# A change to a kernel

A Trainium2 kernel in raw Bass. Each change is traced through the code before it is run; then its result is given, and at the end why.

## The inputs

From the reference program:

~~~python
D_MODEL = 2048
BATCH = 1
SEQ = 256
DEPTH = 1
EPS = 1e-6
NSA_HEAD_DIM = 128
NSA_HEADS = D_MODEL // 256
NSA_KV_GROUPS = 2
NSA_HPG = NSA_HEADS // NSA_KV_GROUPS
NSA_WIDTH = NSA_HEADS * NSA_HEAD_DIM
NSA_KV_WIDTH = NSA_KV_GROUPS * NSA_HEAD_DIM
CMP_BLOCK = 32
CMP_STRIDE = 16
SLC_BLOCK = 64
SLC_TOPK = 16
WINDOW = 512
Q_BLOCK = 128
SEL_BIG = 1e6
RWKV_HEAD_DIM = 64
RWKV_HEADS = D_MODEL // 128
RWKV_WIDTH = RWKV_HEADS * RWKV_HEAD_DIM
W_RANK = 64
A_RANK = 64
G_RANK = 160
LNX_EPS = 64e-5
NSA_COLS = NSA_WIDTH + 6 * NSA_KV_WIDTH + 3 * NSA_HEADS
RWKV_COLS = 3 * RWKV_WIDTH + W_RANK + A_RANK + G_RANK
IN_COLS = NSA_COLS + RWKV_COLS
MIX_WIDTH = NSA_WIDTH + RWKV_WIDTH
MEM_TOKENS = 256
MEM_HEADS = 4
MEM_HEAD_DIM = D_MODEL // MEM_HEADS
N_GROUPS = 4
EXPERTS_PER_GROUP = 8
N_EXPERTS = N_GROUPS * EXPERTS_PER_GROUP
TOP_K_INNER = 2
EXPERT_FF = 256
kernel_name = "hymba_nsa_rwkv7_hiermoe_layer"
~~~

The reference program's inputs, by name, type and shape:

~~~text
x: float32 [1, 256, 2048]
mem: float32 [1, 256, 2048]
ln1_g: float32 [1, 2048]
w_in: float32 [1, 2048, 5944]
cmp_pos_k: float32 [1, 32, 128]
cmp_w1_k: float32 [1, 4096, 128]
cmp_w2_k: float32 [1, 128, 128]
cmp_pos_v: float32 [1, 32, 128]
cmp_w1_v: float32 [1, 4096, 128]
cmp_w2_v: float32 [1, 128, 128]
nsa_norm_g: float32 [1, 1024]
rwkv_mu: float32 [1, 3360]
rwkv_w0: float32 [1, 1024]
rwkv_w_up: float32 [1, 64, 1024]
rwkv_a0: float32 [1, 1024]
rwkv_a_up: float32 [1, 64, 1024]
rwkv_g_up: float32 [1, 160, 1024]
rwkv_k_k: float32 [1, 1024]
rwkv_k_a: float32 [1, 1024]
rwkv_r_k: float32 [1, 16, 64]
rwkv_lnx_g: float32 [1, 1024]
rwkv_lnx_b: float32 [1, 1024]
w_out: float32 [1, 2048, 2048]
ln_mem_g: float32 [1, 2048]
ln2_g: float32 [1, 2048]
wq_mem: float32 [1, 2048, 2048]
wk_mem: float32 [1, 2048, 2048]
wv_mem: float32 [1, 2048, 2048]
wo_mem: float32 [1, 2048, 2048]
ln3_g: float32 [1, 2048]
router_group_w: float32 [1, 2048, 4]
router_group_b: float32 [1, 4]
router_expert_w: float32 [1, 2048, 32]
router_expert_b: float32 [1, 32]
moe_w_gate: float32 [1, 32, 2048, 256]
moe_w_up: float32 [1, 32, 2048, 256]
moe_w_down: float32 [1, 32, 256, 2048]
lnf_g: float32 [2048]
~~~

## The kernel

This version passes the check below. Parts that the changes do not touch are left out, as marked.

~~~python
from contextlib import ExitStack
import concourse.bass as bass
from concourse import mybir
F32 = mybir.dt.float32
F32R = mybir.dt.float32r
I32 = mybir.dt.int32
ALU = mybir.AluOpType
ACT = mybir.ActivationFunctionType
AX = mybir.AxisListType
P = 128
T, D = 256, 2048
NT = T // P
NC = D // P
# ... lines 14 to 20 left out
CH = 64
NCH = T // CH
HEADS = (slice(0, CH), slice(CH, 2 * CH))
# ... lines 24 to 26 left out
MH, MHD = 4, 512
NGR, EPG, NE, FF = 4, 8, 32, 256
# ... lines 29 to 35 stand in the diff
NPW = 5
PW = 1024
BIG = -1e30
class Progress:
    def __init__(self, sem, steps):
        self.sem, self.steps, self.n = sem, list(steps), 0
        self.value = {k: i + 1 for i, k in enumerate(self.steps)}
        assert len(self.value) == len(self.steps)
    def at(self, key):
        return self.sem, self.value[key]
    def mark(self, key):
        assert self.steps[self.n] == key, (self.steps[self.n], key)
        self.n += 1
        return self.sem, 1
def decoder_layer(nc, x_in, mem, ln1_g, w_in, cmp_pos_k, cmp_w1_k, cmp_w2_k, cmp_pos_v, cmp_w1_v,
# ... lines 51 to 55 left out
    with ctx:
        def sem(name):
            return ctx.enter_context(nc.semaphore(name))
        ARENA = 52992
# ... lines 60 to 63 left out
        def over(name, at, *dims, dtype=F32R):
            return nc.alloc_sbuf_tensor_at(name, [P, *dims], dtype, offset=arena_base + 4 * at)
# ... lines 66 to 69 left out
            def take(self, *dims):
                n = 1
                for d in dims:
                    n *= d
                assert self.at + n <= self.end, (self.at, n, self.end)
                k = int(self.at >= FIXED)
                assert k or self.at + n <= FIXED
                v = arenas[k][:, self.at - k * FIXED:self.at + n - k * FIXED]
                self.at += n
                if len(dims) == 1:
                    return v
                names = "abcde"[:len(dims)]
                kw = {c: d for c, d in zip(names[1:], dims[1:])}
                return v.rearrange(f"p ({' '.join(names)}) -> p {' '.join(names)}", **kw)
        UN = NC * UC
        fixed = Region(0, FIXED)
        ring = fixed.take(RING, UN)
        hT_at = fixed.at
        hT = fixed.take(NC, T)
        concat_at = fixed.at
        concatT = fixed.take(NC, T)
        ident = fixed.take(P)
# ... lines 92 to 100 left out
        warm = fixed.take(2)
# ... lines 102 to 110 left out
        masks = r1.take(9, CH)
# ... lines 112 to 137 left out
        S = r1.take(2, 2, CH)
# ... lines 139 to 145 left out
        r1.at = piece_at[4] + 2 * PW
# ... lines 147 to 158 left out
        keep2 = r2.at
# ... lines 160 to 174 left out
        sums = r2.take(2, 4)
# ... lines 176 to 183 left out
        square_junk = over("square_junk", start + NC // 2 * T, NT, D, dtype=mybir.dt.bfloat16)
        assert start + NC * T <= nsa_end
        x = r3.take(NT, D)
        x_end = r3.at
# ... lines 188 to 191 left out
        oT = concatT
        qmT = over("memory_queries", start, NC, T, dtype=F32)
# ... lines 194 to 214 stand in the diff
        tTs = r5.take(2, P)
        G = over("slot_onehots", r5.at, NT, 4 * CAP, dtype=F32)
        r5.take(NT, 4 * CAP)
        Gt = over("scatter_onehots", entries_end, 2, NT, P)
        G_all = over("entry_onehots", entries_end, NT, 2 * T)
        slot_weight, half_factor, factor2 = r5.take(2), r5.take(2), r5.take(2)
# ... lines 221 to 226 left out
        def unit_of(p, kind, e):
            if kind == 2:
                return 6 * p + (6 if p < NPAIR - 1 else 4) + e
            return 6 * p - (2 if p else 0) + (4 if p and kind else 2 * kind) + e
        assert sorted(unit_of(p, k, e) for p in range(NPAIR) for k in range(3) for e in range(2)) == list(range(6 * NPAIR))
# ... lines 232 to 256 stand in the diff
        def slot(s):
            return ring[:, s, :]
# ... lines 259 to 266 left out
        bank = [ctx.enter_context(nc.psum_tensor(f"bank{i}", [P, 512], F32)) for i in range(8)]
# ... lines 268 to 304 left out
        NLU = D // UC
# ... lines 306 to 320 left out
        class Chain:
            def __init__(self, eng, s):
                self.eng, self.s, self.n = eng, s, 0
            def __call__(self, ins):
                self.n += 1
                ins.then_inc(self.s, 1)
                self.eng.wait_ge(self.s, self.n)
        TOKMAJOR = ("vs", "vw", "mv")
        act_proj = Progress(sem("act_projection_copied"), keys)
        pool_c = Progress(sem("pool_constants"), ["warm", "clear", "ident", "masks", "nsa", "moe"])
        pe_c = Progress(sem("pe_params"), ["prm", "gates"])
        dve_c = Progress(sem("dve_params"), ["prm", "mixm", "gds", "gates"])
        act_c = Progress(sem("act_params"), ["tm"])
        LV = range(1, 6)
        pe_rw = Progress(sem("pe_rwkv"), [
# ... lines 336 to 342 left out
        act_rw = Progress(sem("act_rwkv"), [
# ... lines 344 to 347 left out
        dve_rw = Progress(sem("dve_rwkv"), [
# ... lines 349 to 355 left out
        pool_rw = Progress(sem("pool_rwkv"), [
# ... lines 357 to 359 left out
        SUMMED = {"na": 16, "n2": 24, "n3": 32, "nf": 40}
        squared = sem("act_squared")
        NORMS = ("n1", "nm", "na", "n2", "n3")
        fills = {k: (4 if k == "na" else 8) for k in NORMS}
        act_n = Progress(sem("act_norm"), [k for n in NORMS + ("nf",) for k in ([("n1", q, tt) for tt in range(NT) for q in ("sq", "sqrt")]
                                               if n == "n1" else ([] if n in SUMMED else [(n, "sq")]) + [(n, "sqrt")])])
        dve_n = Progress(sem("dve_norm"), [k for n in NORMS for k in
# ... lines 367 to 373 left out
        act_h1 = Progress(sem("tokens_hi"), range(8))
        act_mh = Progress(sem("mem_hi"), range(8))
        dve_ml = Progress(sem("mem_lo"), range(8))
        pe_n = Progress(sem("pe_norm"), [(n, f) for n in NORMS for f in range(fills[n])])
        HT = [(h, tt) for h in range(NH) for tt in range(NT)]
        NHT = len(HT)
        pe_a = Progress(sem("pe_nsa"), ["h", "sum", "kv"] + [
# ... lines 381 to 383 left out
        dve_a = Progress(sem("dve_nsa"), ["cube", "gelu", "kcmp"] + [
            k for i in range(NHT) for k in (("m", i), ("p", i))])
        act_a = Progress(sem("act_nsa"), ["hcw", "hc", "th"] + [
# ... lines 387 to 389 left out
        pool_a = Progress(sem("pool_nsa"), ["blk"])
# ... lines 391 to 396 left out
        PAIRS = NLU // 2
        WC = 2 * UC
# ... lines 399 to 407 left out
        pe_m = Progress(sem("pe_mem"), [k for w, h in MEM_ORDER
                                        for k in ([(w, h, 0), (w, h, 1)] if w == "s" else [(w, h)])])
        dve_m = Progress(sem("dve_mem"), [k for h in range(MH) for k in
                                          [("m", h, 0), ("m", h, 1), ("p", h, 0), ("p", h, 1)]])
        act_m = Progress(sem("act_mem"), [k for w, h in MEM_ORDER
# ... lines 413 to 416 left out
            return bank[4 + 3 * (h % 2)]
# ... lines 418 to 424 stand in the diff
        onehot_g = sem("moe_slot_onehot")
        pe_hs, act_hs, dve_hs = sem("moe_gathered"), sem("moe_gathered_odd"), sem("moe_gathered_even")
        act_pair, dve_pair, pool_pair = sem("moe_first_pair_odd"), sem("moe_first_pair_even"), sem("moe_pair_copied")
# ... lines 428 to 432 left out
        over_full, over_done = sem("round_weights_full"), sem("round_pair_done")
# ... lines 434 to 488 left out
        def flat(ap):
            return ap.rearrange("p a b -> p (a b)")
        block = ctx.enter_context(nc.Block())
        @block.sync
        def _(sp):
# ... lines 494 to 505 left out
            sp.wait_ge(*pool_c.at("clear"))
# ... lines 507 to 547 left out
            def load_unit(expert, kind, i, full):
                if kind < 2:
                    for gu, src in enumerate((moe_w_gate, moe_w_up)):
                        w = src[0, bass.ds(expert, 1)].rearrange("e (p c) n -> p (e c) n", p=P)
                        sp.dma_start(gate_up_unit(i)[:, gu], w[:, kind * (NC // 2):kind * (NC // 2) + NC // 2, :])\
                            .then_inc(full, 16)
                else:
                    w = moe_w_down[0, bass.ds(expert, 1)].rearrange("e (c p) n -> p (e c) n", p=P)
                    for f in range(2):
                        sp.dma_start(down_unit(i)[:, f, :], w[:, f, :]).then_inc(full, 16)
# ... lines 558 to 560 left out
            for n, (_, w) in enumerate(LOOPS):
# ... lines 562 to 571 left out
                if n == 2:
# ... lines 573 to 575 left out
                    sp.dma_start(lnp, ln3_g[0].rearrange("(p c) -> p c", p=P)).then_inc(s_late, 16)
                    sp.dma_start(rw[:, :, 0:NGR], router_group_w[0].rearrange("(c p) n -> p c n", p=P)).then_inc(s_late, 16)
                    sp.dma_start(rw[:, :, NGR:], router_expert_w[0].rearrange("(c p) n -> p c n", p=P)).then_inc(s_late, 16)
                    sp.dma_start(rb[:, 0:NGR], router_group_b[0].partition_broadcast(P)).then_inc(s_late, 16)
                    sp.dma_start(rb[:, NGR:], router_expert_b[0].partition_broadcast(P)).then_inc(s_late, 16)
# ... lines 581 to 589 left out
            def pair_free(p, kind):
                u = unit_of(p, kind, 0)
                for e in range(2):
                    before = u + e - NSLOT
                    for q in range(NPAIR):
                        for k in range(3):
                            if before in (unit_of(q, k, 0), unit_of(q, k, 1)):
                                sp.wait_ge(*((pe_dq, 4 * q + 4) if k == 2 else (pe_gu, 2 * q + k + 1)))
# ... lines 598 to 603 left out
            load_expert(0, 1, 1)
            load_expert(1, 0, 0)
# ... lines 606 to 612 stand in the diff
                pair_free(p, 0)
# ... lines 614 to 620 stand in the diff
            with sp.If(nov > 0):
                with sp.Fori(0, ROUNDS - 1) as r:
                    with sp.Fori(0, NPAIR) as j:
                        v = r * NPAIR + j
# ... lines 625 to 631 stand in the diff
                sp.wait_ge(*dve_n.at(("nf", "out", f)))
                sp.dma_start(out[0, tt * P:tt * P + P, cs], x[:, tt, cs]).then_inc(s_out, 16)
            sp.wait_ge(s_out, 128)
        @block.tensor
        def _(pe):
# ... lines 637 to 639 left out
            def product(k):
# ... lines 641 to 662 left out
                if key[0] in TOKMAJOR:
                    if r == 0:
                        pe.matmul(b2(n % 2, 4), zer, bc(zer.unsqueeze(1), 4, P), start=True, stop=False)
                    half = k % 8 // 4
# ... lines 667 to 670 left out
                else:
                    half, c = divmod(r, NC)
# ... lines 673 to 701 left out
            for f in range(8):
# ... lines 703 to 705 left out
                if f == 1:
                    pe.wait_ge(s_prm, 16 * 18)
                    pe.wait_ge(*pool_c.at("ident"))
                    pe.transpose(bank[2][:, 0:P], tA[:, 0, 0:P], ident)
                    pe.transpose(bank[2][:, P:2 * P], tB[:, 0, 0:P], ident).then_inc(*pe_c.mark("prm"))
# ... lines 711 to 1060 left out
            for what, h in MEM_ORDER:
                if what == "s":
                    memory_scores(h)
                elif what == "t":
                    memory_transposes(h)
                else:
                    memory_values(h)
            looped_tokens(2, normed, (SRC_MEM + MH // 2, SRC_MEM + MH))
# ... lines 1069 to 1075 stand in the diff
                if f in (3, 5, 7):
                    logits(2 * f - 6)
# ... lines 1078 to 1090 stand in the diff
                for t in range(NT):
                    pe.matmul(at, ones, upto[:, t, :], start=t == 0, stop=False)
                if tt == 0:
                    pe.matmul(at, minus, routed[:, 1, :], start=False, stop=False)
                mm = pe.matmul(at, not_before, routed[:, tt, :], start=False, stop=True)
            mm.then_inc(*pe_r.mark("pos"))
            for src, at in ((routed, 0), (upto, 64)):
# ... lines 1098 to 1104 stand in the diff
                for tt in range(NT):
                    for part in range(2):
                        mm = pe.matmul(bank[gather_bank(c)][:, :], h3[:, c, part, tt, :], G_all[:, tt, :],
                                       start=tt + part == 0, stop=tt + part == 2)
                mm.then_inc(pe_hs, 1)
# ... lines 1110 to 1116 left out
            def pair_slots(p):
                if p == 0:
                    pe.wait_ge(*dve_r.at("weights"))
                if p % 2 == 0:
                    pe.wait_ge(onehot_g, p // 2 + 1)
                if p == 1:
                    pe.wait_ge(dve_gt, 1)
# ... lines 1124 to 1133 stand in the diff
                half = q // 2
                def place(e):
                    return unit_of(p, half, e) % NSLOT
                if q % 2 == 0:
                    for e in range(2):
                        pe.wait_ge(unit_full[place(e)], 32 * (unit_of(p, half, e) // NSLOT + 1))
# ... lines 1140 to 1149 stand in the diff
                for j in range(2):
                    mm = pe.transpose(bank[b][:, j * P:j * P + P], hid[:, j * P:j * P + P], ident)
                return mm
            def down_quarter(q, i):
                for f in range(2):
                    for e in range(2):
                        o = slice(e * CAP, e * CAP + CAP)
                        mm = pe.matmul(bank[4 + q][o, :], tTs[:, f, o], down_unit(i(e))[:, f, q * 512:q * 512 + 512],
                                       start=f == 0, stop=f == 1)
                return mm
# ... lines 1160 to 1162 left out
            def down(p):
                pe.wait_ge(act_tT, p + 1)
                for e in range(2):
                    u = unit_of(p, 2, e)
                    pe.wait_ge(unit_full[u % NSLOT], 32 * (u // NSLOT + 1))
                if p:
                    pe.wait_ge(dve_sc, 8 * p)
                for q in range(4):
                    down_quarter(q, lambda e: unit_of(p, 2, e) % NSLOT).then_inc(pe_dq, 1)
# ... lines 1172 to 1176 left out
            def scatter(p, q):
                for f in (2 * q, 2 * q + 1):
# ... lines 1179 to 1181 left out
                        pe.wait_ge(dve_sc, 8 * p + f - 3)
                    elif f < 2:
# ... lines 1184 to 1190 stand in the diff
                if p:
                    pair_slots(p)
                    hidden_transposes(p - 1)
# ... lines 1194 to 1199 stand in the diff
                    scatter(p - 1, 1)
                else:
# ... lines 1202 to 1211 left out
            with pe.If(nov > 0):
                with pe.Fori(0, ROUNDS - 1) as r:
                    with pe.Fori(0, NPAIR) as j:
                        v = r * NPAIR + j
                        pe.wait_ge(over_g, v * 2 + 2)
                        slots(0, lambda tt: round_weights[:, tt, :], 1, 0, 1, 2 * P).then_inc(over_gt, 1)
# ... lines 1218 to 1230 stand in the diff
                                pe.wait_ge(over_lo, v * 4 + f // 2 + 1)
                            if f >= 2:
# ... lines 1233 to 1235 left out
        def _(act):
            act_self_ = Chain(act, act_self)
            A = nc.scalar.activation
            def root(name):
                act.wait_ge(*dve_n.at((name, "var")))
                A(rms_s, rms_r, ACT.Sqrt).then_inc(*act_n.mark((name, "sqrt")))
# ... lines 1242 to 1274 left out
            act.wait_ge(*pool_c.at("warm"))
            ready(ACT.Sqrt, 0)
            for tt in range(NT):
# ... lines 1278 to 1281 left out
                A(rms_s[:, tt:tt + 1], rms_r[:, tt:tt + 1], ACT.Sqrt).then_inc(*act_n.mark(("n1", "sqrt", tt)))
# ... lines 1283 to 1292 left out
            def piece_rounded(p):
# ... lines 1294 to 1302 left out
                nc.scalar.copy(piece_half(p, 0), raw_piece(p)).then_inc(piece_hi, 1)
# ... lines 1304 to 1317 left out
            act.wait_ge(*pool_c.at("masks"))
# ... lines 1319 to 1323 left out
            A(gds[0:32, 1, :], z[0:32, 3, :], ACT.Tanh, scale=0.5).then_inc(*act_c.mark("tm"))
            for n in range(2, FIRST):
                gap()
            for g in range(NGRP):
# ... lines 1328 to 1364 left out
                for c in range(NCH):
                    act.wait_ge(*pe_rw.at(("Z", g, c)))
                    nc.scalar.copy(flat(Zs), bank[2][:, 0:P]).then_inc(*act_rw.mark(("Zs", g, c)))
# ... lines 1368 to 1372 left out
                nc.scalar.copy(flat(tA), bank[7][:, :]).then_inc(*act_rw.mark(("ys", g)))
# ... lines 1374 to 1376 left out
                A(small_v, small_v, ACT.Sqrt).then_inc(*act_rw.mark(("sq2", g)))
# ... lines 1378 to 1406 left out
            nc.scalar.copy(flat(hc), bank[2][:, P:P + 64]).then_inc(*act_a.mark("hc"))
# ... lines 1408 to 1418 left out
            for i in range(NHT + 2):
# ... lines 1420 to 1435 left out
                if 0 < i <= NHT:
# ... lines 1437 to 1443 left out
                    nc.scalar.copy(t_[0:NCMP, 4, :], bank[6][0:NCMP, 0:P]).then_inc(*act_a.mark(("t", i - 1)))
# ... lines 1445 to 1447 left out
                if i > 1:
                    h, tt = HT[i - 2]
                    act.wait_ge(*pe_a.at(("o", i - 2)))
                    nc.scalar.copy(ya[:, tt, h * P:h * P + P], bank[7][:, 0:P]).then_inc(*act_a.mark(("o", i - 2)))
                    act.wait_ge(*act_a.at(("o", i - 2)))
                    if i > 2:
                        act.wait_ge(squared, i - 2)
                    A(junk, ya[:, tt, h * P:h * P + P], ACT.Square, accum_out=rms_p[:, tt, h:h + 1])\
                        .then_inc(squared, 1)
                    gap2()
            def loop_half(s, h):
                nc.scalar.copy(lspl[2 * s + h][:, 0, :], slot(s)[:, h * HU:h * HU + HU]).then_inc(loop_hi, 1)
# ... lines 1460 to 1462 left out
                    loop_half(s, h)
# ... lines 1464 to 1470 stand in the diff
                    if out_copy or weights:
                        act.wait_ge(pe_loop, 2 * i + n * NLU + s + 1)
                    if out_copy:
                        for half in range(2):
                            ins = nc.scalar.copy(qmT[:, bass.ds(4 * i + 2 * s + half, 1), :],
# ... lines 1476 to 1493 left out
            def tokens_hi(i):
                for tt in range(NT):
                    ins = A(h3_part(0, tt, i), x_part(tt, i), ACT.Copy)
                ins.then_inc(*act_r.mark(("h3hi", i)))
# ... lines 1498 to 1507 left out
            for f in range(8):
                normed_hi("n2", f, c_ln2, lambda c: over_concat[:, c, :]).then_inc(src_hi, 1)
# ... lines 1510 to 1514 left out
            act.wait_ge(*dve_n.at(("n2", "factor")))
            for what, h in MEM_ORDER:
# ... lines 1517 to 1523 left out
                elif what == "t":
# ... lines 1525 to 1527 left out
                    nc.scalar.copy(flat(mpT[:, h % 2]), turned_bank(h)[:, :]).then_inc(*act_m.mark(("t", h)))
# ... lines 1529 to 1539 left out
            loop_stream(2, last=True)
            tokens_hi(PAIRS - 1)
            root("n3")
            ready(ACT.Exp, 3)
            act.wait_ge(*pe_r.at("flat"))
            nc.scalar.copy(lgT[0:36, :], bank[2][0:36, 0:T]).then_inc(*act_r.mark("flat"))
            act.wait_ge(*dve_r.at("gd"))
            A(ge, gd_, ACT.Exp).then_inc(*act_r.mark("ge"))
            act.wait_ge(*dve_r.at("m2"))
            A(e2, m2, ACT.Exp).then_inc(*act_r.mark("e2"))
            def gathered(q, first):
                for c in (4 * q + 1, 4 * q + 3):
                    act.wait_ge(pe_hs, c + 1)
                    A(hs[:, c, :], bank[gather_bank(c)][:, :], ACT.Copy, scale=lnp[:, c:c + 1]).then_inc(act_hs, 1)
# ... lines 1554 to 1560 stand in the diff
            def hidden(b):
                return nc.scalar.copy(tTs[:, :, :], b2(b, 4)[:, 0:2, :])
            def down_hi(q):
                return nc.scalar.copy(osp[q % 2][:, 0, :], bank[4 + q][:, :])
# ... lines 1565 to 1567 left out
            def down(p, q):
                act.wait_ge(pe_dq, 4 * p + q + 1)
# ... lines 1570 to 1572 left out
            act.wait_ge(*dve_r.at("base"))
            first = [act.value_load(base_i[0:1, e:e + 1], min_val=0, max_val=2 * T - CAP) for e in range(2)]
            for q in range(4):
                gathered(q, first)
            act.wait_ge(*dve_r.at("ovi"))
            nov = act.value_load(count_i[0:1, 0:1], min_val=0, max_val=1)
            for p in range(NPAIR):
# ... lines 1580 to 1584 left out
                act.wait_ge(pe_gu, 2 * p + 2)
# ... lines 1586 to 1590 left out
            with act.If(nov > 0):
# ... lines 1592 to 1605 left out
                act.wait_ge(over_done, (ROUNDS - 1) * NPAIR + 1)
                A(warmed[:, 0:2], warm, ACT.Sqrt)
            for f in range(8):
                q, tt = divmod(f, 2)
                act.wait_ge(dve_sc, 8 * (NPAIR - 1) + f + 1)
                A(final_junk[:, f, :], x[:, tt, q * 512:q * 512 + 512], ACT.Square,
                  accum_out=rms_p[:, tt, q:q + 1]).then_inc(squared, 1)
            root("nf")
        @block.vector
        def _(dve):
            link = Chain(dve, dve_self)
            V = nc.vector
            def rms_var(name, n):
                if name in SUMMED:
                    dve.wait_ge(squared, SUMMED[name])
# ... lines 1621 to 1649 left out
            dve.wait_ge(*pool_c.at("ident"))
            for tt in range(NT):
                r_, s_ = rms_r[:, tt:tt + 1], rms_s[:, tt:tt + 1]
                dve.wait_ge(*act_n.at(("n1", "sq", tt)))
                V.tensor_scalar(r_, s_, 1.0 / D, EPS, ALU.mult, ALU.add).then_inc(*dve_n.mark(("n1", "var", tt)))
# ... lines 1655 to 1734 left out
                V.tensor_tensor(tA, tD, tA, ALU.subtract).then_inc(*dve_rw.mark(("D", g)))
# ... lines 1736 to 1910 left out
            def tokens_lo(i):
                dve.wait_ge(*act_r.at(("h3hi", i)))
# ... lines 1913 to 1915 left out
            def loop_stream(n, residual=True, last=False):
                def step(i, s, weights):
                    if residual and s == 1:
                        for tt in range(NT):
                            if tt == 0:
                                dve.wait_ge(pe_first, i + PAIRS * (n // 2) + 1)
# ... lines 1922 to 1948 left out
            V.tensor_scalar(query_factor, rms_r, MHD ** -0.5, None, ALU.mult).then_inc(*dve_n.mark(("n2", "factor")))
            dve.wait_ge(*dve_n.at(("n2", "factor")))
# ... lines 1951 to 1979 left out
            for f in range(8):
                normed_out("n3", f, c_ln3)
                if f == 1:
                    rms_var("n3", D)
                if f == 3:
                    rms_factor("n3").then_inc(*dve_n.mark(("n3", "factor")))
# ... lines 1986 to 1991 stand in the diff
            def first_only(dst, eq, w):
# ... lines 1993 to 2001 left out
            TT(gd_, lg[:, :, 0:NGR], bc(rmax.unsqueeze(2), 2, NGR), ALU.subtract).then_inc(*dve_r.mark("gd"))
            dve.wait_ge(*dve_r.at("gd"))
# ... lines 2004 to 2006 left out
            TT(goh, goh, bc(rtop.unsqueeze(2), 2, NGR), ALU.is_equal).then_inc(*dve_r.mark("goh"))
            dve.wait_ge(*dve_r.at("goh"))
# ... lines 2009 to 2017 left out
            V.tensor_reduce(m2, d8, AX.X, ALU.max).then_inc(*dve_r.mark("m2"))
            dve.wait_ge(*dve_r.at("m2"))
# ... lines 2020 to 2026 left out
            V.tensor_tensor_scan(flat(upto), flat(by_tile), flat(routed), 0.0, ALU.mult, ALU.add)\
                .then_inc(*dve_r.mark("routed"))
            dve.wait_ge(*pe_r.at("pos"))
# ... lines 2030 to 2040 left out
            ins.then_inc(*dve_r.mark("all"))
# ... lines 2042 to 2047 left out
            dve.wait_ge(*pe_r.at("cnt"))
# ... lines 2049 to 2051 left out
            V.tensor_copy(base_i, base).then_inc(*dve_r.mark("base"))
            slot_numbers().then_inc(*dve_r.mark("posm"))
            link(V.tensor_reduce(osum[:, 0:1], bank[0][:, 0:NE], AX.X, ALU.max))
            link(V.tensor_scalar(osum[:, 1:2], osum[:, 0:1], float(CAP), None, ALU.is_gt))
            V.tensor_copy(count_i[:, 0:1], osum[:, 1:2]).then_inc(*dve_r.mark("ovi"))
            def expert_weights():
                dve.wait_ge(*act_r.at("ge"))
                link(V.tensor_reduce(pg, ge, AX.X, ALU.add))
                link(V.reciprocal(pg, pg))
                link(TT(pg, pg, factor2, ALU.mult))
                dve.wait_ge(*act_r.at("e2"))
                link(V.tensor_scalar(w1_, e2, 1.0, None, ALU.add))
                link(V.reciprocal(w1_, w1_))
                link(TT(w1_, w1_, pg, ALU.mult))
                link(TT(w2_, w1_, e2, ALU.mult))
                link(V.tensor_scalar(w1_, w1_, 0.5, None, ALU.mult))
                link(V.tensor_scalar(w2_, w2_, 0.5, None, ALU.mult))
                link(TT(c8, o1, bc(w1_.unsqueeze(2), 2, EPG), ALU.mult))
                link(TT(eq8, o2, bc(w2_.unsqueeze(2), 2, EPG), ALU.mult))
                link(TT(c8, c8, eq8, ALU.add))
                V.tensor_copy(comb[:, :, :, 0], bc(rms_r.unsqueeze(2), 2, NPAIR))
                for t in range(NT):
                    for e in range(2):
# ... lines 2075 to 2083 stand in the diff
                    dve.wait_ge(pe_hs, c + 1)
# ... lines 2085 to 2091 stand in the diff
                for e in range(2):
                    o = slice(e * CAP, e * CAP + CAP)
# ... lines 2094 to 2119 left out
                added(scatter_bank(f), f).then_inc(dve_sc, 1)
            dve.wait_ge(*dve_r.at("base"))
# ... lines 2122 to 2128 stand in the diff
                    down(p - 1, 0)
                    down(p - 1, 1)
# ... lines 2131 to 2146 left out
            with dve.If(nov > 0):
                V.tensor_copy(osum[:, 0:1], osum[:, 1:2]).then_inc(over_done, 1)
                with dve.Fori(0, ROUNDS - 1) as r:
                    V.tensor_scalar(edge, edge, float(CAP), None, ALU.add).then_inc(over_base, 1)
# ... lines 2151 to 2154 left out
                    TT(late_entry, entry, bc(edge.unsqueeze(1), 2, NE), ALU.is_gt).then_inc(over_base, 1)
                    dve.wait_ge(over_base, r * 5 + 3)
                    TT(posm, entry, bc(base.unsqueeze(1), 2, NE), ALU.subtract).then_inc(over_base, 1)
                    dve.wait_ge(over_base, r * 5 + 4)
                    TT(posm, posm, late_entry, ALU.mult).then_inc(over_base, 1)
                    with dve.Fori(0, NPAIR) as j:
# ... lines 2161 to 2163 left out
                        V.tensor_copy(round_weights, comb[:, :, bass.ds(j, 1), :].rearrange("p t o c -> p t (o c)"))
                        V.tensor_copy(round_pos, posm[:, :, bass.ds(j * 2, 2)]).then_inc(over_g, 1)
                        dve.wait_ge(over_g, v * 2 + 1)
                        for tt in range(NT):
# ... lines 2168 to 2175 stand in the diff
                        dve.wait_ge(over_th, v + 1)
                        hidden_1(0).then_inc(over_h1, 1)
# ... lines 2178 to 2196 left out
        def _(pool):
            link = Chain(pool, pool_self)
            G_ = nc.gpsimd
            def select(ap, op, base, pattern, ch, fill=0.0):
                return G_.affine_select(out=ap, in_=ap, compare_op=op, fill=fill, base=base, pattern=pattern,
                                        channel_multiplier=ch)
            G_.memset(warm, 0.0).then_inc(*pool_c.mark("warm"))
            G_.memset(tA[:, 0, 0:P], 0.0)
            G_.memset(tB[:, 0, 0:P], 0.0).then_inc(*pool_c.mark("clear"))
            link(G_.memset(ident, 0.0))
            link(select(ident, ALU.not_equal, 0, [[-1, P]], 1, fill=1.0))
            G_.memset(zraw, 0.0).then_inc(*pool_c.mark("ident"))
# ... lines 2209 to 2242 left out
            G_.tensor_copy(maskc[:, 0, 15:16], maskc[:, 0, 15:16]).then_inc(*pool_c.mark("masks"))
# ... lines 2244 to 2271 left out
            for tt in range(NT):
                link(G_.memset(biasw[:, tt, :], 0.0))
                link(select(biasw[:, tt, :], ALU.is_ge, tt * P, [[-1, T]], 1, fill=BIG))
            G_.tensor_copy(biasw[:, 0, 0:1], biasw[:, 0, 0:1]).then_inc(*pool_c.mark("nsa"))
            pool.wait_ge(pe_loop, NLT)
            iota = G_.iota
            link(iota(ioti[:, 0:8], [[-1, 8]], base=8, channel_multiplier=0))
            link(G_.tensor_copy(wtie, ioti[:, 0:8]))
            G_.memset(ones, 1.0)
            G_.memset(minus, -1.0)
            link(G_.memset(not_before, -1.0))
            link(select(not_before, ALU.is_ge, 0, [[-1, P]], 1))
            link(G_.memset(by_tile, 1.0))
# ... lines 2285 to 2304 stand in the diff
                        ins = G_.tensor_scalar(G[:, tt, e * CAP:e * CAP + CAP], iota_r, posm[:, tt, 4 * k + e:4 * k + e + 1],
                                               None, ALU.is_equal)
                ins.then_inc(onehot_g, 1)
# ... lines 2308 to 2313 stand in the diff
        "rwkv_k_a", "rwkv_r_k", "rwkv_lnx_g", "rwkv_lnx_b", "w_out", "ln_mem_g", "ln2_g", "wq_mem", "wk_mem",
        "wv_mem", "wo_mem", "ln3_g", "router_group_w", "router_group_b", "router_expert_w", "router_expert_b",
        "moe_w_gate", "moe_w_up", "moe_w_down", "lnf_g"]
_OUTS = [((1, T, D), "float32")]
# ... lines 2318 to 2328 left out
    for i, (shape, dtype) in enumerate(_OUTS):
# ... lines 2330 to 2335 left out
~~~

## The check

Each version is built for the chip and then run in the instruction-level simulator with its race detector on. The run must end, and the outputs must be finite and agree with the reference within bounds. A version can fail by a data race, a semaphore race, a deadlock, NaN or inf, wrong values, a read of memory that it has not written, or a refusal by the build. The simulator fills memory that was never written with NaN and refuses most reads of bytes that still belong to an earlier tile. The race detector takes semaphore waits and drains, with what follows from them, as order. Queue order serves between TensorE's matmuls and transposes, except in the row-tile case below; on another engine it does not order a compute instruction's write after an earlier compute instruction's read, whatever the distance. It also counts as data races, when nothing orders them, two engines on one PSUM bank and 32-partition quadrant, reads included; two matmuls from different row tiles of one tiling mode into one bank and quadrant; and two Pool instructions in which different Q7 cores both read or both write the same 16 partitions, the cores being counted from each operand's start partition. A wait on an engine's compute instruction covers its earlier compute instructions. Most reads of SBUF or PSUM bytes last written under another tensor's name are refused, padding included.

## Change 1, to the kernel above

~~~diff
--- before.py
+++ after.py
@@ -29,7 +29,7 @@
 CAP = 64
 NPAIR, NQUAD = NE // 2, NE // 4
 ROUNDS = T // CAP
-NSLOT = 7
+NSLOT = 8
 UC = 256
 RING = 4
 NPB = 6
@@ -194,21 +194,25 @@
         HU = UN // 2
         entries_end = start + NC * 2 * T
         assert entries_end + NT * 2 * T <= keep2 - UN
-        units_at = (keep2 - UN, 0, UN, 2 * UN, 3 * UN, concat_at, ARENA - UN)
+        units_at = (keep2 - UN, 0, UN, 2 * UN, 3 * UN, concat_at, ARENA - UN, hT_at)
         expert_unit = [over(f"expert_unit{i}", at, UN, dtype=F32)[:, :] for i, at in enumerate(units_at)]
         h3 = over("h3_by_chunk", start, NC, 2, NT, P)
         hs = over("entries_by_expert", start, NC, 2 * T, dtype=F32)
-        hs_pair = over("pair_entries", hT_at, 2, NC, P, dtype=F32)
         r5 = Region(x_end, ARENA - UN)
-        rw, rb, lnp = r5.take(NC, 36), r5.take(36), r5.take(NC)
+        lnp, rb = r5.take(NC), r5.take(36)
+        hs_pair = over("pair_entries", -(-r5.at // 8) * 8, NC, P, dtype=F32)
+        rw, iota_e, not_before = r5.take(NC, 36), r5.take(2 * T), r5.take(P)
+        ones, minus, lgT = r5.take(P), r5.take(P), r5.take(T)
+        by_tile, upto, lg = r5.take(2, NE), r5.take(2, NE), r5.take(2, 36)
+        rtmp = r5.take(2, NE)
+        first_entry, last_entry, entry_sum = r5.take(2), r5.take(2), r5.take(2)
+        r5.take(-(-(x_end + NC + 36) // 8) * 8 + NC * P - r5.at)
         r5.at = -(-r5.at // 8) * 8
         def take_over(name, *dims):
             v = over(name, r5.at, *dims)
             r5.take(*dims)
             return v
-        late_square_junk = [over(f"late_square_junk{i}", at, D, dtype=mybir.dt.bfloat16)
-                            for i, at in enumerate((entries_end, r5.at))]
-        assert r5.at + D // 2 <= ARENA - 2 * UN and entries_end + D // 2 <= keep2 - UN
+        late_square_junk = over("late_square_junk", entries_end, 2, NT, 512, dtype=mybir.dt.bfloat16)
         osp = [take_over(f"down_hi_lo_{i}", 2, 512) for i in range(2)]
         hid = r5.take(FF)
         thm = r5.take(FF)
@@ -232,25 +236,18 @@
         lspl = [over(f"loop_split{i}", at, 2, HU) for i, at in
                 enumerate((2 * UN, 3 * UN, ARENA - 2 * UN, ARENA - UN))]
         over_hT, over_concat = over("act_over_hT", hT_at, NC, T), over("act_over_concat", concat_at, NC, T)
-        lnf = expert_unit[6][:, 0:D]
+        lnf = expert_unit[unit_of(NPAIR - 1, 0, 0) % NSLOT][:, 0:D]
         final_junk = over("final_square_junk", start, 8, 512, dtype=mybir.dt.bfloat16)
-        iota_e = r5.take(2 * T)
-        iota_r = iota_e[:, 0:CAP]
-        not_before, ones, minus = r5.take(P), r5.take(P), r5.take(P)
-        by_tile, upto = r5.take(2, NE), r5.take(2, NE)
-        first_entry, last_entry, entry_sum = r5.take(2), r5.take(2), r5.take(2)
+        iota_r = r5.take(CAP)
         entry, late_entry = r5.take(2, NE), r5.take(2, NE)
         edge, base = r5.take(NE), r5.take(NE)
-        lg = r5.take(2, 36)
         gd_, ge, geq, goh = (r5.take(2, NGR) for _ in range(4))
         rmax, rtop, pg, m2, e2, w1_, w2_ = (r5.take(2) for _ in range(7))
         d8, eq8, o1, o2, c8 = (r5.take(2, EPG) for _ in range(5))
-        rtmp = r5.take(2, NE)
         comb = r5.take(2, NPAIR, 3)
         routed, posm = r5.take(2, NE), r5.take(2, NE)
         wtie = r5.take(EPG)
         osum = r5.take(2)
-        lgT = r5.take(T)
         ioti = small_i[:, 0:P]
         base_i = small_i[:, P // 2:P // 2 + NE]
         count_i = ctx.enter_context(nc.sbuf_tensor("visit_counts", [P, 4], I32))
@@ -418,7 +415,7 @@
         def output_banks(h):
             return (2, 3) if h % 2 else (5, 6)
         pe_r = Progress(sem("pe_router"), ["flat", "logits", "pos", "cnt"])
-        dve_r = Progress(sem("dve_router"), ["h3lo", "gd", "goh", "m2", "routed", "all", "base", "posm", "ovi", "weights"])
+        dve_r = Progress(sem("dve_router"), ["h3lo", "flat", "gd", "goh", "m2", "routed", "all", "base", "posm", "ovi", "weights"])
         act_r = Progress(sem("act_router"), [("h3hi", i) for i in range(NLU // 2)] + ["flat", "ge", "e2"])
         unit_full = [sem(f"expert_unit{i}_full") for i in range(NSLOT)]
         pe_gu, pe_dq = sem("moe_gate_up_half"), sem("moe_down_quarter")
@@ -606,7 +603,7 @@
             sp.wait_ge(pe_loop, NLT)
             load_expert(1, 0, 1)
             load_expert(0, 2, 0)
-            sp.wait_ge(pe_gu, 1)
+            sp.wait_ge(*pe_r.at("flat"))
             load_expert(0, 2, 1)
             pair_free(1, 1)
             for p in range(2, NPAIR):
@@ -614,7 +611,7 @@
                 pair_free(p - 1, 2)
                 pair_free(p, 1)
             pair_free(NPAIR - 1, 2)
-            sp.wait_ge(pe_dq, 4 * NPAIR - 4)
+            sp.wait_ge(pe_gu, 2 * NPAIR - 1)
             sp.dma_start(lnf, lnf_g.partition_broadcast(P)).then_inc(s_late, 16)
             sp.wait_ge(*dve_r.at("ovi"))
             nov = sp.value_load(count_i[0:1, 0:1], min_val=0, max_val=1)
@@ -625,7 +622,7 @@
                         sp.wait_ge(over_done, v + 1)
                         for kind in range(3):
                             for e in range(2):
-                                load_unit(j * 2 + e, kind, 2 * kind + e, over_full)
+                                load_unit(j * 2 + e, kind, 2 * kind + e + 1, over_full)
             for f in range(8):
                 tt, q = divmod(f, 4)
                 cs = slice(q * (D // 4), q * (D // 4) + D // 4)
@@ -1069,7 +1066,8 @@
             def logits(c0):
                 pe.wait_ge(*dve_n.at(("n3", "out", c0 // 2 + 1)))
                 for c in range(c0, c0 + 4):
-                    mm = pe.matmul(bank[2][0:36, 0:T], rw[:, c, :], hT[:, c, :], start=c == 0, stop=c == NC - 1)
+                    r = c % 2 * 64
+                    mm = pe.matmul(bank[2][r:r + 36, 0:T], rw[:, c, :], hT[:, c, :], start=c < 2, stop=c >= NC - 2)
                 return mm
             for f in range(8):
                 token_transpose("n3", f, 2 * NLU, lambda i: dve_n.at(("n3", "out", i)))
@@ -1078,13 +1076,17 @@
             logits(12).then_inc(*pe_r.mark("flat"))
             def keep_busy(n):
                 for i in range(n):
-                    pe.matmul(bank[7][:, 0:T], hT[:, i, 0:P], hT[:, i, :], start=True, stop=True)
-            keep_busy(1)
+                    pe.matmul(bank[7][:, 0:T], h3[:, i % NC, 0, 0, :], flat(h3[:, i % NC, 0]), start=True, stop=True)
+            pe.wait_ge(*act_r.at(("h3hi", PAIRS - 1)))
+            keep_busy(4)
             pe.wait_ge(*act_r.at("flat"))
+            pe.wait_ge(*dve_r.at("flat"))
             for tt in range(NT):
-                mm = pe.transpose(bank[3][:, tt * 64:tt * 64 + 36], lgT[0:36, tt * P:tt * P + P], ident[0:36, 0:36])
+                for r in (0, 64):
+                    mm = pe.matmul(bank[3][:, tt * 64:tt * 64 + 36], lgT[r:r + 36, tt * P:tt * P + P],
+                                   ident[r:r + 36, r:r + 36], start=r == 0, stop=r == 64)
             mm.then_inc(*pe_r.mark("logits"))
-            keep_busy(10)
+            keep_busy(32)
             pe.wait_ge(*dve_r.at("routed"))
             for tt in range(NT):
                 at = bank[3][:, 64 * tt:64 * tt + NE]
@@ -1098,7 +1100,7 @@
                 for tt in range(NT):
                     mm = pe.matmul(bank[0][:, at:at + NE], ones, src[:, tt, :], start=tt == 0, stop=tt == 1)
             mm.then_inc(*pe_r.mark("cnt"))
-            keep_busy(8)
+            keep_busy(14)
             def gather(c):
                 if c >= 4:
                     pe.wait_ge(act_hs if c % 2 else dve_hs, (c - 4) // 2 + 1)
@@ -1124,10 +1126,10 @@
                 elif p:
                     pe.wait_ge(dve_sc, 8 * (p - 1))
                 slots(p % 2 * P, lambda tt: comb[:, tt, p, :], 2, 0, 3, 0).then_inc(pe_gt, 1)
-            def gate_up_chunk(b, c, k, i):
+            def gate_up_chunk(b, c, i):
                 for e in range(2):
                     o = slice(e * CAP, e * CAP + CAP)
-                    mm = pe.matmul(bank[b][o, :].rearrange("p (g n) -> p g n", g=2), hs_pair[:, k, c, o],
+                    mm = pe.matmul(bank[b][o, :].rearrange("p (g n) -> p g n", g=2), hs_pair[:, c, o],
                                    gate_up_unit(i(e))[:, :, c % (NC // 2), :], start=c == 0, stop=c == NC - 1)
                 return mm
             def gate_up(p, q):
@@ -1140,10 +1142,10 @@
                 if p == 0:
                     pe.wait_ge(act_pair, q + 1)
                     pe.wait_ge(dve_pair, q + 1)
-                else:
-                    pe.wait_ge(pool_pair, p)
+                elif q % 2 == 0:
+                    pe.wait_ge(pool_pair, 2 * p + half - 1)
                 for c in range(4 * q, 4 * q + 4):
-                    mm = gate_up_chunk(p % 2, c, p % 2, place)
+                    mm = gate_up_chunk(p % 2, c, place)
                 if q % 2:
                     mm.then_inc(pe_gu, 1)
             def hidden_turned(b):
@@ -1184,7 +1186,7 @@
                         pe.wait_ge(dve_gt, min(p + 2, NPAIR))
                     scattered(scatter_bank(f), f, q, p % 2).then_inc(pe_sc, 1)
             pe.wait_ge(*dve_r.at("all"))
-            for c in range(NC):
+            for c in range(8):
                 gather(c)
             for p in range(NPAIR):
                 gate_up(p, 0)
@@ -1194,6 +1196,9 @@
                 gate_up(p, 1)
                 if p:
                     down(p - 1)
+                else:
+                    for c in range(8, NC):
+                        gather(c)
                 gate_up(p, 2)
                 if p:
                     scatter(p - 1, 0)
@@ -1218,13 +1223,13 @@
                         pe.wait_ge(over_full, v * 192 + 192)
                         pe.wait_ge(over_copied, v + 1)
                         for c in range(NC):
-                            mm = gate_up_chunk(0, c, 0, lambda e: 2 * (c // (NC // 2)) + e)
+                            mm = gate_up_chunk(0, c, lambda e: 2 * (c // (NC // 2)) + e + 1)
                         mm.then_inc(over_gu, 1)
                         pe.wait_ge(over_hid, v + 1)
                         hidden_turned(0).then_inc(over_tr, 1)
                         pe.wait_ge(over_tT, v + 1)
                         for q in range(4):
-                            mm = down_quarter(q, lambda e: 4 + e)
+                            mm = down_quarter(q, lambda e: 5 + e)
                         mm.then_inc(over_down, 1)
                         for f in range(8):
                             if f % 2 == 0:
@@ -1464,7 +1469,9 @@
             def squares(i, n):
                 for tt in range(NT):
                     act.wait_ge(out_loop, n * NLU + tt + 3 + 2 * i)
-                    A(late_square_junk[tt][:, i * WC:i * WC + WC] if n else square_junk[:, tt, bass.ds(i * WC, WC)], x[:, tt, bass.ds(i * WC, WC)], ACT.Square,
+                    if n and i >= 2:
+                        act.wait_ge(squared, SUMMED["n2"] + NT * (i - 2) + tt + 1)
+                    A(late_square_junk[:, i % 2, tt, :] if n else square_junk[:, tt, bass.ds(i * WC, WC)], x[:, tt, bass.ds(i * WC, WC)], ACT.Square,
                       accum_out=rms_p[:, tt, bass.ds(i, 1)]).then_inc(squared, 1)
             def loop_stream(n, out_copy=False, last=False, square_last=True):
                 def step(i, s, weights):
@@ -1554,7 +1561,7 @@
                 act.wait_ge(act_hs, 2 * q + 2)
                 o = slice(4 * q + 1, 4 * q + 4, 2)
                 for e in range(2):
-                    ins = nc.scalar.copy(hs_pair[:, 0, o, e * CAP:e * CAP + CAP], hs[:, o, bass.ds(first[e], CAP)])
+                    ins = nc.scalar.copy(hs_pair[:, o, e * CAP:e * CAP + CAP], hs[:, o, bass.ds(first[e], CAP)])
                 ins.then_inc(act_pair, 1)
             def tanh(b):
                 return A(thm, bank[b][:, 0:FF], ACT.Tanh, scale=half_factor[:, b:b + 1])
@@ -1986,6 +1993,8 @@
                     dve.wait_ge(*dve_n.at(("n3", "factor")))
                     V.tensor_tensor(factor2, rms_r, rms_r, ALU.mult)
                     tokens_lo(PAIRS - 1).then_inc(*dve_r.mark("h3lo"))
+            dve.wait_ge(*pe_r.at("flat"))
+            V.tensor_copy(lgT[64:100, :], bank[2][64:100, 0:T]).then_inc(*dve_r.mark("flat"))
             dve.wait_ge(*pool_c.at("moe"))
             dve.wait_ge(*pe_r.at("logits"))
             TT = V.tensor_tensor
@@ -2075,9 +2084,9 @@
                         ins = TT(comb[:, t, :, 1 + e].rearrange("p (g j) -> p g j", g=NGR), bc(goh[:, t].unsqueeze(2), NGR, EPG // 2),
                                  bc(c8[:, t].rearrange("p (j e) -> p e j", e=2)[:, e].unsqueeze(1), NGR, EPG // 2), ALU.mult)
                 ins.then_inc(*dve_r.mark("weights"))
-            def pair_copied(k, o, first):
+            def pair_copied(o, first):
                 for e in range(2):
-                    ins = V.tensor_copy(hs_pair[:, k, o, e * CAP:e * CAP + CAP], hs[:, o, bass.ds(first[e], CAP)])
+                    ins = V.tensor_copy(hs_pair[:, o, e * CAP:e * CAP + CAP], hs[:, o, bass.ds(first[e], CAP)])
                 return ins
             def gathered(q, first):
                 for c in (4 * q, 4 * q + 2):
@@ -2085,7 +2094,7 @@
                     V.tensor_scalar(hs[:, c, :], bank[gather_bank(c)][:, :], lnp[:, c:c + 1], None, ALU.mult)\
                         .then_inc(dve_hs, 1)
                 dve.wait_ge(dve_hs, 2 * q + 2)
-                pair_copied(0, slice(4 * q, 4 * q + 3, 2), first).then_inc(dve_pair, 1)
+                pair_copied(slice(4 * q, 4 * q + 3, 2), first).then_inc(dve_pair, 1)
             def slots(turned, at, b, c0, into):
                 V.tensor_copy(Gt[:, into, :, :], bank[turned][:, at:at + 2 * P].rearrange("p (a b) -> p a b", a=2))
                 V.tensor_scalar(half_factor[:, into:into + 1], bank[b][:, c0:c0 + 1], 0.5, None, ALU.mult)
@@ -2122,7 +2131,8 @@
             first = [dve.value_load(base_i[0:1, e:e + 1], min_val=0, max_val=2 * T - CAP) for e in range(2)]
             for q in range(4):
                 gathered(q, first)
-            expert_weights()
+                if q == 1:
+                    expert_weights()
             for p in range(NPAIR):
                 pair_slots(p)
                 if p:
@@ -2168,8 +2178,8 @@
                             ins = TT(G[:, tt, 0:P].rearrange("p (e s) -> p e s", s=CAP), bc(iota_r.unsqueeze(1), 2, CAP),
                                      bc(round_pos[:, tt, :].unsqueeze(2), 2, CAP), ALU.is_equal)
                         ins.then_inc(over_g, 1)
-                        pair_copied(0, slice(0, NC), [dve.value_load(base_i[0:1, bass.ds(j * 2 + e, 1)], min_val=0,
-                                                                     max_val=2 * T - CAP) for e in range(2)])\
+                        pair_copied(slice(0, NC), [dve.value_load(base_i[0:1, bass.ds(j * 2 + e, 1)], min_val=0,
+                                                                  max_val=2 * T - CAP) for e in range(2)])\
                             .then_inc(over_copied, 1)
                         dve.wait_ge(over_gt, v + 1)
                         slots(1, 0, 1, 2 * P, 0).then_inc(over_slots, 1)
@@ -2285,20 +2295,22 @@
             G_.memset(by_tile[:, 1, 0:1], 0.0)
             link(iota(ioti, [[1, P]], base=1, channel_multiplier=0))
             link(G_.tensor_copy(iota_e[:, 0:P], ioti))
+            G_.tensor_copy(iota_r, ioti[:, 0:CAP])
             for k in range(1, 2 * T // P):
                 ins = G_.tensor_scalar(iota_e[:, k * P:k * P + P], iota_e[:, 0:P], float(k * P), None, ALU.add)
             ins.then_inc(*pool_c.mark("moe"))
             def copied_pair(p):
-                if p > 1:
-                    pool.wait_ge(pe_gu, 2 * p - 2)
-                for e in range(2):
-                    at = pool.value_load(base_i[0:1, 2 * p + e:2 * p + e + 1], min_val=0, max_val=2 * T - CAP)
-                    ins = G_.tensor_copy(hs_pair[:, p % 2, :, e * CAP:e * CAP + CAP], hs[:, :, bass.ds(at, CAP)])
-                ins.then_inc(pool_pair, 1)
+                first = [pool.value_load(base_i[0:1, 2 * p + e:2 * p + e + 1], min_val=0, max_val=2 * T - CAP)
+                         for e in range(2)]
+                for half in range(2):
+                    pool.wait_ge(pe_gu, 2 * p + half - 1)
+                    o = slice(NC // 2 * half, NC // 2 * half + NC // 2)
+                    for e in range(2):
+                        ins = G_.tensor_copy(hs_pair[:, o, e * CAP:e * CAP + CAP], hs[:, o, bass.ds(first[e], CAP)])
+                    ins.then_inc(pool_pair, 1)
             pool.wait_ge(*dve_r.at("posm"))
             for k in range(NQUAD):
                 if k:
-                    copied_pair(2 * k)
                     pool.wait_ge(pe_gt, 2 * k)
                 for tt in range(NT):
                     for e in range(4):
@@ -2308,6 +2320,8 @@
                 if k == 0:
                     pool.wait_ge(act_hs, NC // 2)
                     pool.wait_ge(dve_hs, NC // 2)
+                else:
+                    copied_pair(2 * k)
                 copied_pair(2 * k + 1)
 _INS = ["x", "mem", "ln1_g", "w_in", "cmp_pos_k", "cmp_w1_k", "cmp_w2_k", "cmp_pos_v", "cmp_w1_v", "cmp_w2_v",
         "nsa_norm_g", "rwkv_mu", "rwkv_w0", "rwkv_w_up", "rwkv_a0", "rwkv_a_up", "rwkv_g_up", "rwkv_k_k",
~~~

### Trace

**Step 1. Hunks in order.**
- `NSLOT` 7→8. `units_at` gains `hT_at`.
- `hs_pair` loses its pair dimension and moves over `rw, iota_e, not_before, ones, minus, lgT, by_tile, upto, lg, rtmp` and the three `*_entry`/`entry_sum` fields. `late_square_junk` becomes one tensor with two alternating buffers.
- `lnf` moves to the slot of unit 88. `iota_r` becomes its own 64 words.
- `dve_r` gains `"flat"`.
- SP: waits `pe_r` flat before `load_expert(0, 2, 1)`, `pe_gu` 31 before `lnf`, and round loads use units 1..6.
- PE: logits split into output partitions 0:36 and 64:100 of bank 2. `keep_busy` reads `h3`. The logits turn becomes two matmuls per tile into bank 3. `gate_up` waits on half pairs. Gathers split 8+8. Round indices shift by 1.
- ACT: squares wait on `squared`, and `hs_pair` indexing changes.
- DVE: copies `lgT[64:100]`, and `expert_weights` moves after q==1.
- Pool: writes `iota_r`, and `copied_pair` goes in halves.

**Step 2. Eight slots.** Does every unit map to a safe slot? Units 0..3 are pair 0 kinds 0 and 1, units 4,5 are (1,0), and 6,7 are (0,2). Unit 7 is `unit_of(0, 2, 1)`, in slot 7 over hT. Its load waits `pe_r.at("flat")`, which `logits(12)` marks after the last read of hT by `rw[:, c, :], hT[:, c, :]`. `keep_busy` no longer reads hT. Both extents are NC*256 = 4096 words. Middle: (2,0) = units 10,11, before 2,3 = (0,1), so `pair_free` waits `pe_gu` 2. Last: units 94,95 land in slots 6,7. `lnf` takes 88 % 8 = slot 0, whose last reader is half 0 of pair 15; that increment makes `pe_gu` 31 = 2*16-1. The rounds load 1..6, so `lnf` survives, and PE reads `2*(c//8)+e+1` = 1..4 and `5+e`, matching SP's `2*kind+e+1`.

**Step 3. Single hs_pair.** Can Pool overwrite a half still being read? For p=1, half 0 waits `pe_gu` 1 (pair 0, chunks 0..7 read), writes, and raises `pool_pair` to 1; PE at q=0 waits 2+0-1 = 1. Half 1 waits 2 and raises 2, and q=2 waits 2. For p=15 the waits are 29 and 30, and PE waits 29 and 30. Pool's k order: `copied_pair(2)` follows `pe_gt` ≥ 2, which pair_slots(1) supplies in an earlier pair. No cycle appears.

**Step 4. The overlay.** Sizes are 576+512+128+128+128+256+64+64+72+64+6 = 1998 ≤ 2048, with the start rounded up, so the remaining `take` is non-negative. First writers of `hs_pair` are ACT and DVE after `"base"`. `rw` ended at `flat`, `lg` precedes `m2`, and `ones` and `upto` end at `cnt`, which DVE waited for before base. `slot_numbers()` comes after base; its body is left out, so whether it reads an overlaid field is not visible. No printed line shows that it does.

**Step 5. Squares.** n3 squares count from 24. At i=2, tt=0 the wait is 24+0+0+1 = 25, the write from i=0, tt=0; at i=3, tt=1 it is 24+2+1+1 = 28, from i=1, tt=1. Correct. The buffer is 2*2*512 bf16 = 1024 words, the earlier D//2.

**Step 6. Gathers split.** `gate_up(0, 1)` needs `act_pair` 2, hence c = 4..7, and PE has issued 0..7. The second eight come before `gate_up(0, 2)`. ACT's `gathered(2)` waits `pe_hs` 10, which PE then supplies. `expert_weights` needs `ge` and `e2`, issued earlier by ACT. `gather_bank` is left out; no conflict with bank 0 is shown.

**Step 7. Logits, bank 2.** Two accumulations are open at once: `r = c % 2 * 64`, M=36, with `start=c < 2`. The Trainium skill's page on PSUM says a `first_mm` clears one bank over the quadrants it writes. Outputs 0:36 cover quadrants 0 and 1; 64:100 cover 2 and 3. The groups do not clear each other, and contraction is over all 128 partitions, so the row tile is the whole array for both. ACT reads quadrants 0,1 and DVE 2,3, both after `flat`. That is clean, and `lgT` rows 0:36 and 64:100 are both written before PE's `act_r`/`dve_r` flat waits.

**Step 8. The turn of the logits, bank 3.** The new lines are:
`for r in (0, 64):` `pe.matmul(bank[3][:, tt*64:tt*64+36], lgT[r:r+36, ...], ident[r:r+36, r:r+36], start=r == 0, stop=r == 64)`.
Which tiles of the array do these use? The contraction dimension is partitions r..r+36, K=36. More than 32 rows needs a 64-row tile; the one at r=0 occupies row groups 0,1 and the one at r=64 occupies row groups 2,3. The Trainium skill's TensorE page takes the row of the tile position from where `lhsT`/`rhs` start. M is 128 in both, so the columns and the tiling mode agree.

Both write bank 3, partitions 0..127, columns 0..35 for tt=0, then 64..99 for tt=1. Thus the issue order is row tile 0, 64, 0, 64, all into one bank and all four quadrants. Is there anything between them? `mm` gets its only increment, `mark("logits")`, after the loops; no `wait_ge` stands in between. The waits on `act_r` and `dve_r` flat both precede the loop.

Could queue order close it? The check states that queue order serves between TensorE instructions except across row tiles, and names this pair as a race. The PSUM page says likewise that different row tiles may not access the same bank at the same time and that software must synchronize them, with measured collisions or silently wrong sums. The code before used one transpose from rows 0:36 only, so only one row tile reached bank 3 here. This pair is therefore unordered on every run.

**Step 9. Remaining places.** `keep_busy` reads `h3[:, i % 16, 0]` after `("h3hi", PAIRS - 1)`, with all partitions, into bank 7. `iota_r` is written before the `moe` mark. Neither adds anything earlier.

**Step 10. Weighing.** The slot, pair and square counts agree with their waits. The certain fault is the two matmuls from row tiles 0 and 64 accumulating into bank 3 with nothing between them. It is met at the router, before any question about routed values can matter. The forecast is a data race reported there.

Verdict before the run: it fails with a data race (chance of passing: 9 in 100).

### Result

The version failed with a data race.

~~~text
PsumBankConflict: PSUM bank conflict (core 0): PE WRITE(bank3) and the earlier PE WRITE(bank3) both use PSUM bank 3, partitions 0-31, and nothing orders them: the earlier instruction is PE instruction #7664 and engine PE is only synchronized with PE instructions through #7659. PSUM collision: two Tensor Engine matmuls from different row tiles (stationary operands at SBUF partitions 0 and 64, tiling mode 64x128) write the same PSUM bank quadrant (partitions 0-127 and 0-127) without ordering. The PE array runs different row tiles of one tiling mode concurrently; on trn2 this is NRT error 1004 (PSUM_COLLISION) at 4 or more fp32 columns per matmul and silently wrong sums at 1-2 columns.
Prior Instruction I-8405 :  PE Matmult wait:S[dve_router]>=2 out=[dt.float32@bank3_set:[[512, 128], [1, 36]]] in=[dt.float32@arena_fixed_set+24576:[[25280, 36], [1, 36]], dt.float32@arena_phases_set+18932:[[27712, 36], [1, 128]]] start_tensor_calc=True stop_tensor_calc=False tile_size=(64, 128) tile_position=(0, 0) 
Current Instruction I-8406 :  PE Matmult out=[dt.float32@bank3_set:[[512, 128], [1, 36]]] in=[dt.float32@arena_fixed_set+1642560:[[25280, 36], [1, 36]], dt.float32@arena_phases_set+1792500:[[27712, 36], [1, 128]]] start_tensor_calc=False stop_tensor_calc=True tile_size=(64, 128) tile_position=(64, 0) 
~~~

## Trying a fix

Step 8 found this fault: PE instructions I-8405 and I-8406 are the r=0 and r=64 matmuls for tt=0, at `tile_position` (0, 0) and (64, 0), both writing bank 3. A completion wait must stand, or an explicit drain, at every change of row tile in this loop.

~~~diff
--- before.py
+++ after.py
@@ -415,5 +415,5 @@
         def output_banks(h):
             return (2, 3) if h % 2 else (5, 6)
-        pe_r = Progress(sem("pe_router"), ["flat", "logits", "pos", "cnt"])
+        pe_r = Progress(sem("pe_router"), ["flat", ("turned", 0), ("turned", 1), "logits", "pos", "cnt"])
         dve_r = Progress(sem("dve_router"), ["h3lo", "flat", "gd", "goh", "m2", "routed", "all", "base", "posm", "ovi", "weights"])
         act_r = Progress(sem("act_router"), [("h3hi", i) for i in range(NLU // 2)] + ["flat", "ge", "e2"])
@@ -1083,7 +1083,10 @@
             pe.wait_ge(*dve_r.at("flat"))
             for tt in range(NT):
-                for r in (0, 64):
+                for k, r in enumerate((64 * tt, 64 - 64 * tt)):
                     mm = pe.matmul(bank[3][:, tt * 64:tt * 64 + 36], lgT[r:r + 36, tt * P:tt * P + P],
-                                   ident[r:r + 36, r:r + 36], start=r == 0, stop=r == 64)
+                                   ident[r:r + 36, r:r + 36], start=k == 0, stop=k == 1)
+                    if k == 0:
+                        mm.then_inc(*pe_r.mark(("turned", tt)))
+                        pe.wait_ge(*pe_r.at(("turned", tt)))
             mm.then_inc(*pe_r.mark("logits"))
             keep_busy(32)
~~~

The row tiles now run 0, wait, 64, 64, wait, 0, so each change of row tile follows a completed matmul. Each tile's group closes before the next `start` clears the bank's bits, so both sums survive. The two new `pe_r` keys shift the later values, which printed waits take through `at`. What remains is what the race hid: the unprinted `slot_numbers` may touch overlaid fields, and `gather_bank` may meet bank 0. A pass is more likely than not. Chance of passing: 69 in 100.

The patched version passed the check.

The run confirms that waits at both changes of row tile clear the conflict and that the later router steps pass in the simulator; the patched version was not run on a chip. It cures the fault and gives up the overlap of row tiles within each pair. "A completion wait must stand" holds only while both row tiles, of one tiling mode, write one bank and quadrant. `slot_numbers` and `gather_bank` were named as guesses at left-out lines.

## Why change 1 failed

The deciding rule is in the check and in the PSUM page of the Trainium skill: matmuls from different row tiles of one tiling mode may not access one bank and quadrant at the same time, and software must order them. Before the change, one transpose per token tile started at partition 0, so one row tile wrote this bank here. A chip would be harmed: the page measured error 1004 at 4 or more fp32 columns, and each matmul here writes 36. This kernel's chip run: not run.

The trace in hindsight. The forecast of the trace was right, and step 8 decided it. Step 4's sum, 1998 against 2048, recounts.

Step 4 left `slot_numbers()` open because its body is not printed, and step 6 left `gather_bank` open. The failing run stopped before either; the patched version keeps both arrangements, so its pass finds no fault in them in the simulator, which is not proof for a chip. The same pass includes the eight slots, the half-pair waits and the split logits in bank 2 of steps 2, 3 and 7, though no run tested one of these hunks alone. No second fault was reported.

To carry over. When TensorE instructions whose operand slices start at different SBUF partitions write one PSUM bank and quadrant, whether or not they accumulate into the same columns, work out each one's row tile and tiling mode, because TensorE queue order does not order writes from different row tiles of one tiling mode into one bank and quadrant.
